# A change to a kernel

A Trainium2 kernel in Tile for eight cores. Each change is traced through the code before it is run; then its result is given, and at the end why.

## The inputs

From the reference program:

~~~python
D_MODEL = 1024
BATCH = 1
SEQ = 256
DEPTH = 2
GRID_W = 64
CTX_LEN = 256
N_MOD = 9
RET_HEADS = 4
RET_DK = 256
RET_DV = 512
RET_CHUNK = 128
ATT_HEADS = 8
ATT_KV_HEADS = 2
ATT_HD = 128
Q_BLOCK = 128
FFN_DIM = 2816
ROPE_THETA = 10000.0
EPS = 1e-6
N_RET = (DEPTH + 1) // 2
N_ATT = DEPTH // 2
ADA_SCALE = 0.5
kernel_name = "hybrid_retention_gqa_macaron_dit"
F32 = jnp.float32
_drawn_inputs = setup_float32
def setup_float32(seed: int = 0) -> dict:
    key = jax.random.key(0)
    ks = jax.random.split(key, 20)
    D = D_MODEL
    nrm = lambda k, shp, fan: jax.random.normal(k, shp, F32) * fan ** -0.5
    ret_in = RET_HEADS * (2 * RET_DK + 2 * RET_DV)
    att_in = (ATT_HEADS + 2 * ATT_KV_HEADS) * ATT_HD
    base = jnp.log(-jnp.log1p(-(2.0 ** (-5.0 - jnp.arange(RET_HEADS, dtype=F32)))))
    return {
        "x": jax.random.normal(ks[0], (BATCH, SEQ, D), F32),
        "c": jax.random.normal(ks[1], (BATCH, D), F32),
        "ctx": jax.random.normal(ks[2], (BATCH, CTX_LEN, D), F32),
        "c_ctx": jax.random.normal(ks[3], (D,), F32),
        "ada_w": nrm(ks[4], (DEPTH, D, N_MOD * D), D) * ADA_SCALE,
        "ada_b": 0.01 * jax.random.normal(ks[5], (DEPTH, N_MOD * D), F32),
        "norm_g": 1.0 + 0.02 * jax.random.normal(ks[6], (DEPTH, 3, D), F32),
        "ffn_w1": nrm(ks[7], (DEPTH, 2, D, 2 * FFN_DIM), D),
        "ffn_w2": nrm(ks[8], (DEPTH, 2, FFN_DIM, D), FFN_DIM),
        "ret_w_in": nrm(ks[9], (N_RET, D, ret_in), D),
        "ret_w_out": nrm(ks[10], (N_RET, RET_HEADS * RET_DV, D), RET_HEADS * RET_DV),
        "ret_decay_f": base[None] + 0.01 * jax.random.normal(ks[11], (N_RET, RET_HEADS), F32),
        "ret_decay_b": base[None] + 0.01 * jax.random.normal(ks[12], (N_RET, RET_HEADS), F32),
        "att_w_qkv": nrm(ks[13], (N_ATT, D, att_in), D),
        "att_w_o": nrm(ks[14], (N_ATT, ATT_HEADS * ATT_HD, D), ATT_HEADS * ATT_HD),
        "att_q_gain": 1.0 + 0.02 * jax.random.normal(ks[15], (N_ATT, ATT_HD), F32),
        "att_k_gain": 1.0 + 0.02 * jax.random.normal(ks[16], (N_ATT, ATT_HD), F32),
        "final_g": 1.0 + 0.02 * jax.random.normal(ks[17], (D,), F32),
    }
def setup_float32(seed=0):
    import zlib
    import numpy as np
    out = dict(_drawn_inputs(seed))
    spreads = {}
    factors = {'ada_b': 4.237, 'norm_g': 5.705, 'att_q_gain': 8.0, 'att_k_gain': 8.0, 'final_g': 2.869}
    for name, (base, spread) in spreads.items():
        noise = np.random.default_rng([zlib.crc32(name.encode()), seed]).standard_normal(out[name].shape)
        drawn = base * np.exp(spread * noise) if base else spread * noise
        out[name] = __import__('jax').numpy.asarray(drawn.astype(out[name].dtype))
    for name, factor in factors.items():
        out[name] = (out[name] * factor).astype(out[name].dtype)
    return out
def setup_inputs():
    return {k: jnp.asarray(v).astype(jnp.bfloat16) for k, v in setup_float32(0).items()}
~~~

## The kernel

This version passes the check below. Parts that the changes do not touch are left out, as marked.

~~~python
import numpy as np
import concourse.bass as bass
from concourse import mybir
BF = mybir.dt.bfloat16
F16 = mybir.dt.float16
F32 = mybir.dt.float32
ALU = mybir.AluOpType
AF = mybir.ActivationFunctionType
ALL = ("core_a", "core_b", "hbm")
T = 256
EPS = 1e-6
HSC = 2.0 ** -5
OSC = 2.0 ** -8
def input_shard_spec():
    return {
        "x": (None, None, ALL),
        "ctx": (None, None, ALL),
        "c": (None, ALL),
        "c_ctx": (ALL,),
        "ada_w": (None, ALL, None),
        "norm_g": (None, None, ALL),
        "final_g": (ALL,),
# ... lines 23 to 45 left out
class Order:
    def __init__(self):
        self.now, self.gens, self.flags = 0.0, [], {}
    def spawn(self, gen, prio, ready=None, flag=None):
        self.gens.append([self.now if ready is None else ready, prio, gen, flag, False])
    def set_prio(self, prio):
        self.cur[1] = prio
    def up(self, name):
        return name in self.flags and self.flags[name] <= self.now
    def raise_flag(self, name, after=0.0):
        self.flags[name] = self.now + after
    def run(self):
        while self.gens:
            best = None
            for g in self.gens:
                t = g[0]
                if g[3] is not None:
                    if g[3] not in self.flags:
                        continue
                    t = max(t, self.flags[g[3]])
                key = (max(t, self.now), g[1] - 100 * g[4])
                if best is None or key < best[0]:
                    best = (key, g)
            assert best is not None, [(g[1], g[3]) for g in self.gens]
            (t, _), g = best
            self.now = t
            self.cur = g
            try:
                r = next(g[2])
            except StopIteration:
                self.gens.remove(g)
                continue
            self.now += r[0]
            g[0] = self.now + r[1]
            g[3] = r[2] if len(r) > 2 else None
            g[4] = len(r) > 3
def kernel(tc, ins, outs):
    nc = tc.nc
    with tc.manual_schedule():
        _kernel(tc, nc, ins, outs[0])
def _kernel(tc, nc, ins, out):
    V, S, G, PE, SP = nc.vector, nc.scalar, nc.gpsimd, nc.tensor, nc.sync
# ... lines 88 to 97 left out
    GRP = [list(range(8))]
    MM = 0.125
    with tc.sbuf_pool(name="w", bufs=1) as wp, tc.sbuf_pool(name="st", bufs=1) as st, \
            tc.sbuf_pool(name="tmp", bufs=2) as tp, \
            tc.psum_pool(name="ps", bufs=6) as pp, tc.psum_pool(name="pt", bufs=2) as pq:
        def psum(w=512, dt=F32):
            return pp.tile([128, w], dt, name="ps", tag="ps")
        def psmall(w, dt=F32):
            return pq.tile([128, w], dt, name="pt", tag="pt")
        NR = 29
        rows = st.tile([64, 128], BF, name="rows")
        V.memset(rows[0:2, :], 0.0)
        xin = [st.tile([128, 2, 128], BF, name=f"xin{s}") for s in range(2)]
        ids = st.tile([128, 256], F16, name="ids")
        dec = st.tile([128, 2], BF, name="dec")
        pm = st.tile([128, 8], F32, name="pm")
        ident, rotm = ids[:, 0:128], ids[:, 128:256]
        ada = [wp.tile([128, 9 * 1024], BF, name=f"ada{l}") for l in range(2)]
        w1 = [[None, None], [None, None]]
        w2 = [[None, None], [None, None]]
        for l, f in ((0, 0), (0, 1), (1, 0)):
            w1[l][f] = wp.tile([128, 8, 704], BF, name=f"w1_{l}{f}")
            w2[l][f] = wp.tile([128, 3, 1024], BF, name=f"w2_{l}{f}")
        wri = wp.tile([128, 8, 1024], BF, name="wri")
        wro = wp.tile([128, 2, 1024], BF, name="wro")
        cs = st.tile([128, 2, 256], F16, name="cs")
        ccol = st.tile([128, 2], BF, name="ccol")
        dtab = st.tile([128, 3, 512], BF, name="dtab")
        zero1 = st.tile([128, 1], F32, name="zero1")
        V.memset(zero1[:], 0.0)
        dum = st.tile([128, 1], F32, name="dum")
# ... lines 129 to 141 left out
        S.dma_start(out=dec[:, 1:2], in_=ins["ret_decay_b"][:, :].to_broadcast([128, 1]))
        S.dma_start(out=dtab[:, 2, :], in_=d_dm[:, :])
        SP.dma_start(out=rows[26:27, :], in_=ins["final_g"][:].unsqueeze(0))
        SP.dma_start(out=rows[27:28, :], in_=ins["att_q_gain"][:, :])
        SP.dma_start(out=rows[28:29, :], in_=ins["att_k_gain"][:, :])
        pend = []
        def load(dst, src, depth=2, after=None):
            i = SP.dma_start(out=dst, in_=src)
            if after is not None or len(pend) >= depth:
                tc.add_manual_dep(i.ins, after.ins.name if after is not None else pend[-depth], mybir.DependencyInfo(
                    mybir.DependencyClass.Sync, mybir.DependencyReason.DATA), reason="pace the weight loads")
            pend.append(i.ins.name)
        def load_w1(l, f, gs=(0, 1), khs=(0, 1), after=None):
            v = ins["ffn_w1"][l, f, :, :].rearrange("(k p) (g n) -> p k g n", p=128, g=2)
            for g in gs:
                for kh in khs:
                    load(w1[l][f][:, 4 * kh:4 * kh + 4, 352 * g:352 * g + 352],
                         v[:, 4 * kh:4 * kh + 4, g, bass.ds(pid * 352, 352)],
                         after=after)
        def load_w2(l, f, after=None):
            v = ins["ffn_w2"][l, f, :, :]
            load(w2[l][f][:, 0:2, :], v[0:256, :].rearrange("(k p) n -> p k n", p=128), after=after)
            load(w2[l][f][0:96, 2, :], v[256:352, :])
        def load_ret():
            v = ins["ret_w_in"][0, :, :].rearrange("(k p) n -> p k n", p=128)
            hd = pid // 2
            load(wri[:, :, 256:512], v[:, :, bass.ds(hd * 256 + 1024, 256)])
            load(wri[:, :, 0:256], v[:, :, bass.ds(hd * 256, 256)])
            load(wri[:, :, 512:768], v[:, :, bass.ds(pid * 256 + 2048, 256)])
            load(wri[:, :, 768:1024], v[:, :, bass.ds(pid * 256 + 4096, 256)])
            load(cs[:], d_ret[:, :, :])
        load_w1(0, 0, gs=(0,), khs=(0,))
        def load_ada(l, j0, j1):
            for j in range(j0, j1):
                load(ada[l][:, 1024 * j:1024 * j + 1024], ins["ada_w"][l, :, 1024 * j:1024 * j + 1024])
        def early_loads(after):
            load_w2(0, 0, after=after)
            load_ada(0, 3, 9)
            load_ret()
            load(pm[:], d_pid[bass.ds(pid, 1), :, :].rearrange("o p f -> (o p) f"))
            load(wro[:], ins["ret_w_out"][0, :, :].rearrange("(k p) n -> p k n", p=128))
            load_w1(0, 1)
            load_w2(0, 1)
            load_ada(1, 0, 9)
            load_w1(1, 0)
            load_w2(1, 0)
        lt = wp.tile([128, 8192], BF, name="wri2", tag="wri")
        wqk = lt[:, 0:3072].rearrange("p (k n) -> p k n", k=8)
        wao = lt[:, 3072:4096]
        csa = st.tile([128, 2, 256], F32, name="csa", tag="csa")
        lt = wp.tile([128, 9 * 1024], BF, name="late", tag="ada0")
        w1[1][1] = lt[:, 0:5632].rearrange("p (k n) -> p k n", k=8)
        w2[1][1] = lt[:, 5632:8704].rearrange("p (k n) -> p k n", k=3)
        def late_loads():
            v = ins["att_w_qkv"][0, :, :].rearrange("(k p) n -> p k n", p=128)
            kv = pid // 4
            load(wqk[:, :, 128:256], v[:, :, bass.ds(kv * 128 + 1024, 128)])
            load(wqk[:, :, 256:384], v[:, :, bass.ds(kv * 128 + 1280, 128)])
            load(wqk[:, :, 0:128], v[:, :, bass.ds(pid * 128, 128)])
            load(wao, ins["att_w_o"][0, :, :])
            load(csa[:], d_att[:, :, :])
            load_w1(1, 1)
            load_w2(1, 1)
        H = [st.tile([128, 8, T + 1], F16, name=f"H{s}") for s in range(2)]
        R = [st.tile([128, 8, T], F16, name=f"R{s}") for s in range(2)]
        FO = R[1]
        NSUM = 14
        SU = [st.tile([128, 8, 2], F32, name=f"SU{i}") for i in range(NSUM)]
        MJ = [(0, 0, 3), (0, 3, 9), (1, 0, 9)]
        RM = [st.tile([128, 8, 2 * (j1 - j0)], F32, name=f"RM{i}") for i, (l, j0, j1) in enumerate(MJ)]
        nsum = [0]
        od = Order()
        ones_b = st.tile([128, 1], BF, name="ones_b")
        V.memset(ones_b[:], 1.0)
        cols = st.tile([128, NR], F32, name="cols")
        identb = st.tile([128, 128], BF, name="identb")
        sc4 = st.tile([128, 4], BF, name="sc4")
        scf = st.tile([128, 2], F32, name="scf")
# ... lines 220 to 223 left out
        X = [st.tile([128, T], F32, name=f"X{s}") for s in range(2)]
        mod = st.tile([128, 18, 2], F32, name="mod")
        gsc = st.tile([128, 6, 2], F32, name="gsc")
        gat = st.tile([128, 6, 2], F32, name="gat")
        gw = st.tile([128, 6], F32, name="gw")
        V.memset(gw[:], 0.5)
        V.memset(gw[:, 1:5:3], 1.0)
        with tc.collective(replica_groups=GRP, shared_outs=[t[:] for t in H + R + SU + RM], sems=44) as cc:
            sems = list(cc.sems)
            def gather(dst, src):
                sem = sems.pop(0)
                inc = cc.remote_dma_broadcast_einops(dst, src, remote_sem=sem, repeat="R p f -> S p R f")
                cc.wait_inc(sem, inc, acquire=[dst])
            def alltoall(dst, src):
                sem = sems.pop(0)
                inc = cc.remote_dma_broadcast_einops(dst, src, remote_sem=sem, rearrange="R p S f -> S p R f")
                cc.wait_inc(sem, inc, acquire=[dst])
            def modulation(i):
                l, j0, j1 = MJ[i]
                n = j1 - j0
                p = psmall(32 * n)
                for j in range(j0, j1):
                    for r in range(8):
                        o = (j - j0) * 8 + r
                        PE.matmul(p[:, 4 * o:4 * o + 4], lhsT=ada[l][:, 1024 * j + 128 * r:1024 * j + 128 * r + 128],
                                  rhs=sc4[:], start=True, stop=True)
                    if i:
                        yield (0.5, 0.0)
                lo = tp.tile([128, 8 * n, 2], F32, name="mlo", tag="mlo", bufs=1)
                src = tp.tile([128, 8, 2 * n], F32, name="msrc", tag=f"msrc{i}", bufs=1)
                pv = p[:].rearrange("p (o q) -> p o q", q=4)
                V.tensor_copy(lo[:], pv[:, :, 2:4])
                w = V.tensor_tensor(src[:].rearrange("p r (j s) -> p r j s", s=2),
                                pv[:, :, 0:2].rearrange("p (j r) s -> p r j s", r=8),
                                lo[:].rearrange("p (j r) s -> p r j s", r=8), op=ALU.add)
                alltoall(RM[i][:], src[:])
                if i == 0:
                    load_w1(0, 0, gs=(0,), khs=(1,), after=w)
                    load_w1(0, 0, gs=(1,))
                yield (0.0, 2.0)
                mj = mod[:, 9 * l + j0:9 * l + j1, :]
                V.tensor_reduce(mj, RM[i][:].rearrange("p r (j s) -> p j s r", s=2), axis=mybir.AxisListType.X, op=ALU.add)
                V.tensor_tensor(mj, mj, cols[:, 2 + 9 * l + j0:2 + 9 * l + j1].unsqueeze(2).to_broadcast([128, n, 2]),
                                op=ALU.add)
                sets = {0: ((0, 1),), 1: ((1, 3),), 2: ((3, 6),)}[i]
                for k, e in sets:
                    V.scalar_tensor_tensor(gsc[:, k:e, :], mod[:, 3 * k + 1:3 * e:3, :], 1.0,
                                           cols[:, 20 + k:20 + e].unsqueeze(2).to_broadcast([128, e - k, 2]),
                                           op0=ALU.add, op1=ALU.mult)
                    V.tensor_tensor(gat[:, k:e, :], mod[:, 3 * k + 2:3 * e:3, :],
                                    gw[:, k:e].unsqueeze(2).to_broadcast([128, e - k, 2]), op=ALU.mult)
                od.raise_flag(f"mod{i}")
            nhalf = st.tile([128, 2], F32, name="nhalf")
            V.memset(nhalf[:], -0.5)
            epst = {}
            def eps_tile(v):
                if v not in epst:
                    epst[v] = st.tile([128, 1], F32, name=f"eps{len(epst)}")
                    V.memset(epst[v][:], v)
                return epst[v][:]
            for e in (EPS * HSC * HSC / 8, EPS * OSC * OSC / 2, EPS):
                eps_tile(e)
            def rsqrt(v, name, dt=F16):
                r = st.tile([128, 2], dt, name=name)
                G.tensor_tensor(r[:], v, nhalf[:], op=ALU.pow)
                return r
            def bcast_tok(r, n, name):
                pb = psmall(128 * n)
                for b in range(n):
                    PE.matmul(pb[:, 128 * b:128 * b + 128], lhsT=r[:, b:b + 1].to_broadcast([128, 128]),
                              rhs=ident, start=True, stop=True)
                rb = tp.tile([128, 128 * n], F32, name=name, tag="rb%d" % n, bufs=4)
                S.activation(rb[:], pb[:], AF.Copy)
                return rb
            def send_sums(sq_list, scale, eps):
# ... lines 299 to 305 left out
                own = st.tile([128, 2], F32, name=f"own{i}")
# ... lines 307 to 312 left out
            def token_total(i, masked=False):
                tot = st.tile([128, 2], F32, name=f"tot{i}")
                src = SU[i][:].rearrange("p r b -> p b r")
                if masked:
                    sel = st.tile([128, 2, 8], F32, name=f"sel{i}")
                    V.tensor_tensor(sel[:], src, pm[:].unsqueeze(1).to_broadcast([128, 2, 8]), op=ALU.mult)
                    src = sel[:]
                V.tensor_reduce(tot[:], src, axis=mybir.AxisListType.X, op=ALU.add)
                return tot
            def norm(s, n):
                src = tp.tile([128, T + 1], F16, name="hsrc", tag="hsrc%d" % s)
                if n:
                    S.activation(src[:, 0:T], X[s][:], AF.Copy, scale=gsc[:, n, s:s + 1])
                else:
                    w = V.tensor_scalar(src[:, 0:T], X[s][:], gsc[:, n, s:s + 1], None, op0=ALU.mult)
                    if s == 0:
                        early_loads(w)
                i = 9 * (n // 3) + 3 * (n % 3)
                V.tensor_copy(src[:, T:T + 1], mod[:, i, s:s + 1])
                gather(H[s][:], src[:])
                key = f"rbc{s}{n}"
                res[key] = []
                if n:
                    sq = tp.tile([128, T], BF, name="xsq", tag="xsq")
                    S.activation(sq[:], X[s][:], AF.Square)
                    od.spawn(close(key, sq, None), -100, ready=od.now + 2.5)
                    yield (0.0, 5.0)
                else:
                    od.spawn(close(key, None, first_sums[s]), -100, ready=od.now + 2.0)
                    yield (0.0, 3.5)
                return key
            res = {}
            def close(key, sq, i):
                if sq is not None:
                    i = norm_sums(sq)
                    yield (0.1, 2.4)
                tot = token_total(i)
                r = rsqrt(tot[:], f"r{i}")
                yield (0.0, 1.1)
                res[key] += [r, bcast_tok(r, 2, "rbc")]
                od.raise_flag(key, 0.4)
            first_sums = {}
            def norm_sums(sq):
                return send_sums([sq[:]], HSC * HSC / 1024.0, EPS * HSC * HSC / 8)
            def reduce_add(s, n, pe=False):
                g = gat[:, n, s:s + 1]
                if pe:
                    p = psum(T)
                    for k in range(8):
                        PE.matmul(p[:], lhsT=ident, rhs=R[s][:, k, :], start=(k == 0), stop=(k == 7))
                    V.scalar_tensor_tensor(X[s][:], p[:], g, X[s][:], op0=ALU.mult, op1=ALU.add)
                    return
                a = tp.tile([128, 4, T], F16, name="ra", tag="ra", bufs=1)
                b = tp.tile([128, 2, T], F16, name="rb_", tag="rb_", bufs=1)
                V.tensor_tensor(a[:], R[s][:, 0:4, :], R[s][:, 4:8, :], op=ALU.add)
                V.tensor_tensor(b[:], a[:, 0:2, :], a[:, 2:4, :], op=ALU.add)
                for h in range(2):
                    V.scalar_tensor_tensor(X[s][:], b[:, h, :], g, X[s][:], op0=ALU.mult, op1=ALU.add)
            def project_out(s, lhs, rhs, scale=None):
                n = len(lhs)
                src = tp.tile([128, 8, T], F16, name="ysrc", tag="ysrc", bufs=1)
                ps = []
                for q in range(4):
                    p = psum(512)
                    ps.append(p)
                    for a in range(n - 1):
                        PE.matmul(p[:, 0:T], lhsT=lhs[a](2 * q), rhs=rhs[a], start=(a == 0), stop=False)
                    yield ((n - 1) * MM, 0.0)
                sc = None
                for q in range(4):
                    p = ps[q]
                    PE.matmul(p[:, 0:T], lhsT=lhs[n - 1](2 * q), rhs=rhs[n - 1], start=False, stop=True)
                    for a in range(n):
                        PE.matmul(p[:, T:2 * T], lhsT=lhs[a](2 * q + 1), rhs=rhs[a], start=(a == 0), stop=(a == n - 1))
                    if scale is not None and sc is None:
                        yield (0.0, 0.0, scale[0])
                        sc = scale[1][0]
                    dst = src[:, 2 * q:2 * q + 2, :]
                    pv = p[:].rearrange("p (d t) -> p d t", d=2)
                    if sc is not None:
                        V.tensor_tensor(dst, pv, sc[:].unsqueeze(1).to_broadcast([128, 2, T]), op=ALU.mult)
                    elif q == 1:
                        V.tensor_copy(dst, pv)
                    else:
                        S.activation(dst, pv, AF.Copy)
                    yield ((n + 1) * MM, 0.0)
                alltoall(R[s][:], src[:])
            def ffn(s, l, f, fin):
                a_sb = tp.tile([128, 3, T], F16, name="a_sb", tag="a_sb")
                HT = ((0, 128), (1, 128), (2, 96))
                pend_, late = [], []
                def evacuate(ht, hp, acc):
                    rbc = res[fin][1]
                    tg = tp.tile([128, T], F32, name="tg", tag="tg", bufs=3)
                    tu = tp.tile([128, T], F16, name="tu", tag="tu", bufs=3)
                    bb = tp.tile([128, 2], F32, name="bb", tag="bb", bufs=3)
                    V.tensor_tensor(tg[0:hp, :], acc[0][0:hp, 0:T], rbc[0:hp, :], op=ALU.mult)
                    S.activation(bb[0:hp, 0:1], acc[0][0:hp, T:T + 1], AF.Copy)
                    S.activation(tg[0:hp, :], tg[0:hp, :], AF.Silu, bias=bb[0:hp, 0:1])
                    V.tensor_tensor(tu[0:hp, :], acc[1][0:hp, 0:T], rbc[0:hp, :], op=ALU.mult)
                    S.activation(bb[0:hp, 1:2], acc[1][0:hp, T:T + 1], AF.Copy)
                    if late:
                        late.pop()()
                    late.append(lambda: V.scalar_tensor_tensor(a_sb[0:hp, ht, :], tu[0:hp, :], bb[0:hp, 1:2],
                                                               tg[0:hp, :], op0=ALU.add, op1=ALU.mult))
                for ht, hp in HT:
                    acc = []
                    for g in range(2):
                        p = psum(T + 1)
                        c0 = 352 * g + 128 * ht
                        for k in range(8):
                            PE.matmul(p[0:hp, :], lhsT=w1[l][f][:, k, c0:c0 + hp], rhs=H[s][:, k, :],
                                      start=(k == 0), stop=(k == 7))
                        acc.append(p)
                        yield (8 * MM, 0.0)
                    pend_.append((ht, hp, acc))
                    if ht and not od.up(fin):
                        yield (0.0, 0.0, fin)
                    while pend_ and od.up(fin):
                        evacuate(*pend_.pop(0))
                late.pop()()
                yield (0.0, 1.2)
                W = w2[l][f]
                yield from project_out(s, [lambda o, ht=ht, hp=hp: W[0:hp, ht, 128 * o:128 * o + 128] for ht, hp in HT],
                                       [a_sb[0:hp, ht, :] for ht, hp in HT])
            def values(s, W, c0, width, r, name, v):
                pb = psum(width)
                for k in range(8):
                    PE.matmul(pb[:], lhsT=H[s][:, k, T:T + 1].to_broadcast([128, 128]),
                              rhs=W[:, k, c0:c0 + width], start=(k == 0), stop=(k == 7))
                bv = tp.tile([128, width], F32, name="bv", tag="bv")
                S.activation(bv[:], pb[:], AF.Copy)
                rf = tp.tile([128, 2], F32, name="rf", tag="rf", bufs=4)
                V.tensor_copy(rf[:], r[:])
                yield (8 * MM * width / 256, 0.0)
                for b in range(2):
                    p = psum(width)
                    for k in range(8):
                        PE.matmul(p[:], lhsT=H[s][:, k, 128 * b:128 * b + 128], rhs=W[:, k, c0:c0 + width],
                                  start=(k == 0), stop=(k == 7))
                    V.scalar_tensor_tensor(v[:, b, :], p[:], rf[:, b:b + 1], bv[:], op0=ALU.mult, op1=ALU.add)
                    yield (8 * MM * width / 256, 0.0)
            def proj_mm(s, W, c0):
                p = psum(T + 1)
                for k in range(8):
                    PE.matmul(p[:], lhsT=W[:, k, c0:c0 + 128], rhs=H[s][:, k, :], start=(k == 0), stop=(k == 7))
                return p
            def proj_ev(p, rbc):
                u = tp.tile([128, T], F32, name="pu", tag="pu", bufs=3)
                b = tp.tile([128, 1], F32, name="pb", tag="pb", bufs=8)
                V.tensor_tensor(u[:], p[:, 0:T], rbc[:], op=ALU.mult)
                S.activation(b[:], p[:, T:T + 1], AF.Copy)
                return u, b
            mxx = st.tile([128, 2, 256], F32, name="mxx")
            mxc = st.tile([128, 2, 256], F32, name="mxc")
            def masks():
                lnk = float(np.log(OSC / 16.0))
                lg = st.tile([128, 2], F32, name="lg")
                bias = st.tile([128, 3], F32, name="mbias")
                nlb = st.tile([128, 1], F32, name="nlb")
                V.memset(bias[:, 2:3], lnk)
                e = [tp.tile([128, 512], F32, name=f"e{i}", tag=("ra", "sg")[i], bufs=1) for i in range(2)]
                S.activation(lg[:], dec[:], AF.Exp)
                V.tensor_scalar(lg[:], lg[:], -1.0, None, op0=ALU.mult)
                V.tensor_scalar(bias[:, 0:2], lg[:], 256.0, lnk, op0=ALU.mult, op1=ALU.add)
                V.tensor_scalar(nlb[:], lg[:, 1:2], -1.0, None, op0=ALU.mult)
                fx, fc = mxx[:].rearrange("p i t -> p (i t)"), mxc[:].rearrange("p i t -> p (i t)")
                S.activation(fc, dtab[:, 2, :], AF.Exp, scale=lg[:, 0:1], bias=bias[:, 0:1])
                S.activation(e[1][:], dtab[:, 2, :], AF.Exp, scale=nlb[:], bias=bias[:, 1:2])
                d0, d1, d2 = dtab[:, 0, :], dtab[:, 1, :], dtab[:, 2, :]
                V.tensor_scalar(d0, d2, 0.0, 1e30, op0=ALU.is_lt, op1=ALU.mult)
                V.tensor_scalar(d1, d2, 0.0, 1e30, op0=ALU.is_gt, op1=ALU.mult)
                V.tensor_tensor(d0, d0, d2, op=ALU.max)
                V.scalar_tensor_tensor(d1, d2, -1.0, d1, op0=ALU.mult, op1=ALU.max)
                S.activation(fx, d0, AF.Exp, scale=lg[:, 0:1], bias=bias[:, 2:3])
                S.activation(e[0][:], d1, AF.Exp, scale=lg[:, 1:2], bias=bias[:, 2:3])
                S.activation(dum[:], zero1[:], AF.Silu)
                def add():
                    V.tensor_tensor(fx, fx, e[0][:], op=ALU.add)
                    V.tensor_tensor(fc, fc, e[1][:], op=ALU.add)
                return add
            ret_k, ret_v = {}, {}
            def retention(s, fin):
                qk, rbc = [], None
                for nm, c0 in (("k", 256), ("q", 0)):
                    ps = []
                    for i in range(2):
                        ps.append(proj_mm(s, wri, c0 + 128 * i))
                        yield (8 * MM, 0.0)
                    if rbc is None:
                        yield (0.0, 0.0, fin)
                        r, rbc = res[fin]
                    d = tp.tile([128, 2, T], F16, name=f"ret_{nm}{s}", tag=f"ret_{nm}{s}", bufs=1)
                    for i in range(2):
                        u, b = proj_ev(ps[i], rbc)
                        S.activation(d[:, i, :], u[:], AF.Identity, bias=b[:])
                    if s == 0:
                        w = tp.tile([128, 2, T], F16, name=f"rot_{nm}", tag=f"rot_{nm}", bufs=1)
                        m = [tp.tile([128, 2, T], F16, name=f"rm{i}", tag=f"rm{i}", bufs=1) for i in range(2)]
                        cos, sin = cs[:, 0, :], cs[:, 1, :]
                        V.tensor_tensor(m[0][:], d[:], cos.unsqueeze(1).to_broadcast([128, 2, T]), op=ALU.mult)
                        V.tensor_tensor(m[1][:], d[:], sin.unsqueeze(1).to_broadcast([128, 2, T]), op=ALU.mult)
                        V.tensor_tensor(w[:, 0, :], m[0][:, 0, :], m[1][:, 1, :], op=ALU.subtract)
                        V.tensor_tensor(w[:, 1, :], m[0][:, 1, :], m[1][:, 0, :], op=ALU.add)
                        d = w
                    qk.append(d)
                ret_k[s], q = qk
                ret_v[s] = tp.tile([128, 2, 256], F16, name=f"ret_v{s}", tag=f"ret_v{s}", bufs=1)
                yield from values(s, wri, 512, 256, r, f"ret_v{s}", ret_v[s])
                od.raise_flag(f"retkv{s}", 0.5)
                sg = tp.tile([128, 2, T], F32, name="sg", tag="sg", bufs=1)
                for i in range(2):
                    p = proj_mm(s, wri, 768 + 128 * i)
                    u, b = proj_ev(p, rbc)
                    S.activation(sg[:, i, :], u[:], AF.Silu, bias=b[:])
                    yield (8 * MM, 0.0)
                blocks = [(1, i, mxc if s == 0 else mxx) for i in range(2)]
                if s == 0:
                    blocks = [(0, i, mxx) for i in range(2)] + blocks
                P = []
                for (ks, i, M) in blocks:
                    p = psum(T)
                    for d in range(2):
                        PE.matmul(p[:], lhsT=ret_k[ks][:, d, 128 * i:128 * i + 128], rhs=q[:, d, :],
                                  start=(d == 0), stop=(d == 1))
                    t = tp.tile([128, T], F16, name="rP", tag="rP", bufs=4)
                    V.tensor_tensor(t[:], p[:], M[:, i, :], op=ALU.mult)
                    P.append(t)
                yield (2 * len(blocks) * MM, 0.6, None, True)
                go = tp.tile([128, 2, T], F16, name="go", tag="go", bufs=1)
                sqs = []
                for d in range(2):
                    p = psum(T)
                    for a, (ks, i, M) in enumerate(blocks):
                        PE.matmul(p[:], lhsT=ret_v[ks][:, i, 128 * d:128 * d + 128], rhs=P[a][:],
                                  start=(a == 0), stop=(a == len(blocks) - 1))
                    sq = tp.tile([128, T], BF, name="osq", tag="osq")
                    S.activation(sq[:], p[:], AF.Square)
                    sqs.append(sq[:])
                    V.tensor_tensor(go[:, d, :], p[:], sg[:, d, :], op=ALU.mult)
                yield (2 * len(blocks) * MM, 0.9, None, True)
                i = send_sums(sqs, 1.0 / 512.0, EPS * OSC * OSC / 2)
                sc_ = {}
                def close_o():
                    tot = token_total(i, masked=True)
                    ro = rsqrt(tot[:], f"r{i}")
                    yield (0.0, 1.1)
                    sc_[0] = bcast_tok(ro, 2, "rob")
                    od.raise_flag(f"rob{s}", 0.3)
                od.spawn(close_o(), -100, ready=od.now + 2.4)
                yield (0.2, 1.8)
                yield from project_out(s, [lambda o, k=k: wro[:, k, 128 * o:128 * o + 128] for k in range(2)],
                                       [go[:, k, :] for k in range(2)], scale=(f"rob{s}", sc_))
            gains = {"q": cols[:, 27:28], "k": cols[:, 28:29]}
            kall = st.tile([128, 512], F16, name="kall")
            att_v = [st.tile([128, 2, 128], F16, name=f"att_v{s}") for s in range(2)]
            def headnorm(p, rbc, gain, dst, rope, name):
                u, b = proj_ev(p, rbc)
                sq = tp.tile([128, T], BF, name="hsq", tag="hsq")
                S.activation(sq[:], u[:], AF.Square, bias=b[:])
                gb = tp.tile([128, 1], F32, name="gb", tag="gb", bufs=3)
                V.tensor_tensor(gb[:], b[:], gain, op=ALU.mult)
                w = tp.tile([128, T], F32, name="hw", tag="hw", bufs=2)
                S.activation(w[:], u[:], AF.Identity, scale=gain, bias=gb[:])
                yield (0.0, 1.2)
                p = psmall(2)
                for a in range(2):
                    PE.matmul(p[:, a:a + 1], lhsT=sq[:, 128 * a:128 * a + 128], rhs=ones_b[:], start=True, stop=True)
                tot = st.tile([128, 2], F32, name=name + "_t")
                S.activation(tot[:], p[:], AF.Identity, scale=1.0 / 128.0, bias=eps_tile(EPS))
                r = rsqrt(tot[:], name)
                yield (0.1, 1.0)
                rb = bcast_tok(r, 2, "hrb")
                if not rope:
                    V.tensor_tensor(dst, w[:], rb[:], op=ALU.mult)
                    yield (0.1, 0.7)
                else:
                    wn = tp.tile([128, T], F16, name="wn", tag="wn")
# ... lines 591 to 594 left out
                    m0 = tp.tile([128, T], F32, name="am0", tag="am0", bufs=1)
                    m1 = tp.tile([128, T], F32, name="am1", tag="am1", bufs=1)
# ... lines 597 to 600 left out
                od.raise_flag(name)
            def att_ctx(fin):
                p = proj_mm(1, wqk, 128)
                yield (8 * MM, 0.0)
                yield (0.0, 0.0, fin)
                r, rbc = res[fin]
                od.spawn(headnorm(p, rbc, gains["k"], kall[:, 256:512], False, "ak1"), -100)
                yield from values(1, wqk, 256, 128, r, "att_v1", att_v[1])
                od.raise_flag("av1", 0.5)
            def attention(fin):
                q = tp.tile([128, T], F16, name="att_q", bufs=1)
# ... lines 612 to 625 left out
                ISQ = 128.0 ** -0.5
                pT = tp.tile([128, 4, T], F16, name="pT", bufs=1)
                pes = []
                for b in range(2):
                    p = psum(512)
                    PE.matmul(p[:], lhsT=q[:, 128 * b:128 * b + 128], rhs=kall[:], start=True, stop=True)
                    mx = tp.tile([128, 1], F32, name="mx")
                    V.tensor_reduce(mx[:], p[:], axis=mybir.AxisListType.X, op=ALU.max)
                    V.tensor_scalar(mx[:], mx[:], -ISQ, None, op0=ALU.mult)
                    pe_ = tp.tile([128, 512], F16, name="pe_")
                    rs = tp.tile([128, 1], F32, name="rs")
                    S.activation(pe_[:], p[:], AF.Exp, bias=mx[:], scale=ISQ, accum_out=rs[:])
                    pes.append((pe_, rs))
                for b in range(2):
                    pe_, rs = pes[b]
                    V.reciprocal(rs[:], rs[:])
                    V.tensor_scalar(pe_[:], pe_[:], rs[:], None, op0=ALU.mult)
                    pt = psum(512, F16)
                    for a in range(4):
                        PE.transpose(pt[:, 128 * a:128 * a + 128], pe_[:, 128 * a:128 * a + 128], ident)
                    V.tensor_copy(pT[:, :, 128 * b:128 * b + 128], pt[:].rearrange("p (a t) -> p a t", a=4))
                S.activation(dum[:], zero1[:], AF.Silu)
                po = psum(T)
                for a in range(4):
                    PE.matmul(po[:], lhsT=att_v[a // 2][:, a % 2, :], rhs=pT[:, a, :], start=(a == 0), stop=(a == 3))
                o = tp.tile([128, T], F16, name="att_o", bufs=1)
                S.activation(o[:], po[:], AF.Copy)
                src = tp.tile([128, 8, T], F16, name="ysrc", tag="ysrc", bufs=1)
                for q4 in range(4):
                    p = psum(512)
                    for d in range(2):
                        o_ = 2 * q4 + d
                        PE.matmul(p[:, T * d:T * d + T], lhsT=wao[:, 128 * o_:128 * o_ + 128], rhs=o[:],
                                  start=True, stop=True)
                    dst, pv = src[:, 2 * q4:2 * q4 + 2, :], p[:].rearrange("p (d t) -> p d t", d=2)
                    if q4 % 2:
                        V.tensor_copy(dst, pv)
                    else:
                        S.activation(dst, pv, AF.Copy)
                alltoall(R[0][:], src[:])
            A2A = 3.2
            def stream(s):
                p = 1 - s
                fin = yield from norm(s, 0)
                yield from ffn(s, 0, 0, fin)
                yield (0.0, A2A, "mod1", True)
                od.set_prio(2 + p)
                reduce_add(s, 0)
                fin = yield from norm(s, 1)
                if s == 0:
                    yield (0.0, 0.0, "retkv1")
                yield from retention(s, fin)
                if s == 0:
                    late_loads()
                yield (0.0, A2A, None, True)
                od.set_prio(4 + p)
                reduce_add(s, 1)
                fin = yield from norm(s, 2)
                yield from ffn(s, 0, 1, fin)
                yield (0.0, A2A, "mod2", True)
                od.set_prio(6 + p)
                reduce_add(s, 2)
                fin = yield from norm(s, 3)
                yield from ffn(s, 1, 0, fin)
                yield (0.0, A2A, None, True)
                od.set_prio(8 + p)
                reduce_add(s, 3)
                fin = yield from norm(s, 4)
                if s == 1:
                    yield from att_ctx(fin)
                    return
                yield from attention(fin)
                yield (0.0, A2A, None, True)
                reduce_add(0, 4, pe=True)
                fin = yield from norm(0, 5)
                yield from ffn(0, 1, 1, fin)
                yield (0.0, A2A, None, True)
                reduce_add(0, 5, pe=True)
                sq = tp.tile([128, T], BF, name="xsq", tag="xsq")
                S.activation(sq[:], X[0][:], AF.Square)
                xf = tp.tile([128, T], F16, name="xf", bufs=1)
                fgs = st.tile([128, 1], F32, name="fgs")
                V.tensor_scalar(fgs[:], cols[:, 26:27], HSC, None, op0=ALU.mult)
                S.activation(xf[:], X[0][:], AF.Copy, scale=fgs[:])
                pf = psum(T, F16)
                for b in range(2):
                    PE.transpose(pf[:, 128 * b:128 * b + 128], xf[:, 128 * b:128 * b + 128], ident)
                fsrc = tp.tile([128, T], F16, name="fsrc", bufs=1)
                V.tensor_copy(fsrc[:], pf[:])
                gather(FO[:], fsrc[:])
                i = norm_sums(sq)
                tot = token_total(i)
                rf = rsqrt(tot[:], f"r{i}", F32)
                for b in range(2):
                    ob = tp.tile([128, 8, 128], BF, name="ob")
                    src = FO[:].rearrange("p r (b f) -> p b r f", b=2)[:, b]
                    if b:
                        V.tensor_scalar(ob[:], src, rf[:, b:b + 1], None, op0=ALU.mult)
                    else:
                        S.activation(ob[:], src, AF.Copy, scale=rf[:, b:b + 1])
                    (SP if b else S).dma_start(out=out[0, 128 * b:128 * b + 128, :],
                                               in_=ob[:].rearrange("p r f -> p (r f)"))
            m0 = modulation(0)
            next(m0)
            add_masks = masks()
            for s in (1, 0):
                px = psmall(256, BF)
                for b in range(2):
                    PE.transpose(px[:, 128 * b:128 * b + 128], xin[s][:, b, :], identb[:])
                V.tensor_copy(X[s][:], px[:])
                sq = tp.tile([128, T], BF, name="xsq", tag="xsq")
                V.tensor_tensor(sq[:], X[s][:], X[s][:], op=ALU.mult)
                first_sums[s] = sq
            pr = psmall(64, BF)
            PE.transpose(pr[:, 0:NR], rows[0:NR, :], identb[0:NR, 0:NR])
            V.tensor_copy(cols[:], pr[:, 0:NR])
            V.tensor_scalar(cols[:, 20:26], cols[:, 20:26], HSC, None, op0=ALU.mult)
            for s in (1, 0):
                first_sums[s] = norm_sums(first_sums[s])
            warm = psum(512)
            for i in range(14):
                PE.matmul(warm[:], lhsT=identb[:], rhs=ada[0][:, 0:512], start=True, stop=True)
            for _ in m0:
                pass
            od.now = 9.0
            od.spawn(stream(1), 0)
            od.spawn(stream(0), 1)
            def late_masks():
                add_masks()
                yield (0.0, 0.0)
            od.spawn(late_masks(), 4, ready=11.0)
            od.spawn(modulation(1), -1, ready=19.0)
            od.spawn(modulation(2), -1, ready=58.0)
            od.run()
~~~

## The check

Each version is built for the chip and then run in the instruction-level simulator with its race detector on. The run must end, and the outputs must be finite and agree with the reference within bounds. A version can fail by a data race, a semaphore race, a deadlock, NaN or inf, wrong values, a read of memory that it has not written, or a refusal by the build. The simulator fills memory that was never written with NaN and refuses most reads of bytes that still belong to an earlier tile. Tile gives a tile its slot at its first write; tiles of one tag take their slots in the order in which the code first writes them, while other ready work may be reordered; a deadlock over slots is found when the kernel is built.

## Change 1, to the kernel above

~~~diff
--- before.py
+++ after.py
@@ -145,7 +145,7 @@
         SP.dma_start(out=rows[27:28, :], in_=ins["att_q_gain"][:, :])
         SP.dma_start(out=rows[28:29, :], in_=ins["att_k_gain"][:, :])
         pend = []
-        def load(dst, src, depth=2, after=None):
+        def load(dst, src, depth=3, after=None):
             i = SP.dma_start(out=dst, in_=src)
             if after is not None or len(pend) >= depth:
                 tc.add_manual_dep(i.ins, after.ins.name if after is not None else pend[-depth], mybir.DependencyInfo(
@@ -372,21 +372,21 @@
                 n = len(lhs)
                 src = tp.tile([128, 8, T], F16, name="ysrc", tag="ysrc", bufs=1)
                 ps = []
+                sc = None
+                if scale is not None:
+                    yield (0.0, 0.0, scale[0], True)
+                    sc = scale[1][0]
                 for q in range(4):
                     p = psum(512)
                     ps.append(p)
                     for a in range(n - 1):
                         PE.matmul(p[:, 0:T], lhsT=lhs[a](2 * q), rhs=rhs[a], start=(a == 0), stop=False)
-                    yield ((n - 1) * MM, 0.0)
-                sc = None
+                    yield ((n - 1) * MM, 0.0, None, True)
                 for q in range(4):
                     p = ps[q]
                     PE.matmul(p[:, 0:T], lhsT=lhs[n - 1](2 * q), rhs=rhs[n - 1], start=False, stop=True)
                     for a in range(n):
                         PE.matmul(p[:, T:2 * T], lhsT=lhs[a](2 * q + 1), rhs=rhs[a], start=(a == 0), stop=(a == n - 1))
-                    if scale is not None and sc is None:
-                        yield (0.0, 0.0, scale[0])
-                        sc = scale[1][0]
                     dst = src[:, 2 * q:2 * q + 2, :]
                     pv = p[:].rearrange("p (d t) -> p d t", d=2)
                     if sc is not None:
@@ -395,7 +395,7 @@
                         V.tensor_copy(dst, pv)
                     else:
                         S.activation(dst, pv, AF.Copy)
-                    yield ((n + 1) * MM, 0.0)
+                    yield ((n + 1) * MM, 0.0, None, True)
                 alltoall(R[s][:], src[:])
             def ffn(s, l, f, fin):
                 a_sb = tp.tile([128, 3, T], F16, name="a_sb", tag="a_sb")
@@ -426,7 +426,7 @@
                         acc.append(p)
                         yield (8 * MM, 0.0)
                     pend_.append((ht, hp, acc))
-                    if ht and not od.up(fin):
+                    if not od.up(fin):
                         yield (0.0, 0.0, fin)
                     while pend_ and od.up(fin):
                         evacuate(*pend_.pop(0))
@@ -471,7 +471,12 @@
                 bias = st.tile([128, 3], F32, name="mbias")
                 nlb = st.tile([128, 1], F32, name="nlb")
                 V.memset(bias[:, 2:3], lnk)
-                e = [tp.tile([128, 512], F32, name=f"e{i}", tag=("ra", "sg")[i], bufs=1) for i in range(2)]
+                e = [tp.tile([128, 512], F32, name=f"e{i}", tag=("ra", "pT")[i], bufs=1) for i in range(2)]
+                d0, d1, d2 = dtab[:, 0, :], dtab[:, 1, :], dtab[:, 2, :]
+                V.tensor_scalar(d0, d2, 0.0, 1e30, op0=ALU.is_lt, op1=ALU.mult)
+                V.tensor_scalar(d1, d2, 0.0, 1e30, op0=ALU.is_gt, op1=ALU.mult)
+                V.tensor_tensor(d0, d0, d2, op=ALU.max)
+                V.scalar_tensor_tensor(d1, d2, -1.0, d1, op0=ALU.mult, op1=ALU.max)
                 S.activation(lg[:], dec[:], AF.Exp)
                 V.tensor_scalar(lg[:], lg[:], -1.0, None, op0=ALU.mult)
                 V.tensor_scalar(bias[:, 0:2], lg[:], 256.0, lnk, op0=ALU.mult, op1=ALU.add)
@@ -479,11 +484,6 @@
                 fx, fc = mxx[:].rearrange("p i t -> p (i t)"), mxc[:].rearrange("p i t -> p (i t)")
                 S.activation(fc, dtab[:, 2, :], AF.Exp, scale=lg[:, 0:1], bias=bias[:, 0:1])
                 S.activation(e[1][:], dtab[:, 2, :], AF.Exp, scale=nlb[:], bias=bias[:, 1:2])
-                d0, d1, d2 = dtab[:, 0, :], dtab[:, 1, :], dtab[:, 2, :]
-                V.tensor_scalar(d0, d2, 0.0, 1e30, op0=ALU.is_lt, op1=ALU.mult)
-                V.tensor_scalar(d1, d2, 0.0, 1e30, op0=ALU.is_gt, op1=ALU.mult)
-                V.tensor_tensor(d0, d0, d2, op=ALU.max)
-                V.scalar_tensor_tensor(d1, d2, -1.0, d1, op0=ALU.mult, op1=ALU.max)
                 S.activation(fx, d0, AF.Exp, scale=lg[:, 0:1], bias=bias[:, 2:3])
                 S.activation(e[0][:], d1, AF.Exp, scale=lg[:, 1:2], bias=bias[:, 2:3])
                 S.activation(dum[:], zero1[:], AF.Silu)
@@ -493,7 +493,7 @@
                 return add
             ret_k, ret_v = {}, {}
             def retention(s, fin):
-                qk, rbc = [], None
+                rbc = None
                 for nm, c0 in (("k", 256), ("q", 0)):
                     ps = []
                     for i in range(2):
@@ -515,12 +515,16 @@
                         V.tensor_tensor(w[:, 0, :], m[0][:, 0, :], m[1][:, 1, :], op=ALU.subtract)
                         V.tensor_tensor(w[:, 1, :], m[0][:, 1, :], m[1][:, 0, :], op=ALU.add)
                         d = w
-                    qk.append(d)
-                ret_k[s], q = qk
-                ret_v[s] = tp.tile([128, 2, 256], F16, name=f"ret_v{s}", tag=f"ret_v{s}", bufs=1)
-                yield from values(s, wri, 512, 256, r, f"ret_v{s}", ret_v[s])
-                od.raise_flag(f"retkv{s}", 0.5)
-                sg = tp.tile([128, 2, T], F32, name="sg", tag="sg", bufs=1)
+                    if nm == "q":
+                        q = d
+                        break
+                    ret_k[s] = d
+                    ret_v[s] = tp.tile([128, 2, 256], F16, name=f"ret_v{s}", tag=f"ret_v{s}", bufs=1)
+                    yield from values(s, wri, 512, 256, r, f"ret_v{s}", ret_v[s])
+                    od.raise_flag(f"retkv{s}", 0.5)
+                    if s == 1:
+                        od.set_prio(3.5)
+                sg = tp.tile([128, 2, T], F16, name="sg", tag="sg", bufs=2)
                 for i in range(2):
                     p = proj_mm(s, wri, 768 + 128 * i)
                     u, b = proj_ev(p, rbc)
@@ -535,18 +539,18 @@
                     for d in range(2):
                         PE.matmul(p[:], lhsT=ret_k[ks][:, d, 128 * i:128 * i + 128], rhs=q[:, d, :],
                                   start=(d == 0), stop=(d == 1))
-                    t = tp.tile([128, T], F16, name="rP", tag="rP", bufs=4)
+                    t = tp.tile([128, T], F16, name="rP", tag="rP", bufs=6)
                     V.tensor_tensor(t[:], p[:], M[:, i, :], op=ALU.mult)
                     P.append(t)
                 yield (2 * len(blocks) * MM, 0.6, None, True)
-                go = tp.tile([128, 2, T], F16, name="go", tag="go", bufs=1)
+                go = tp.tile([128, 2, T], F16, name="go", tag="go", bufs=2)
                 sqs = []
                 for d in range(2):
                     p = psum(T)
                     for a, (ks, i, M) in enumerate(blocks):
                         PE.matmul(p[:], lhsT=ret_v[ks][:, i, 128 * d:128 * d + 128], rhs=P[a][:],
                                   start=(a == 0), stop=(a == len(blocks) - 1))
-                    sq = tp.tile([128, T], BF, name="osq", tag="osq")
+                    sq = tp.tile([128, T], BF, name="osq", tag="osq", bufs=4)
                     S.activation(sq[:], p[:], AF.Square)
                     sqs.append(sq[:])
                     V.tensor_tensor(go[:, d, :], p[:], sg[:, d, :], op=ALU.mult)
@@ -665,30 +669,30 @@
                 alltoall(R[0][:], src[:])
             A2A = 3.2
             def stream(s):
-                p = 1 - s
+                first = 1 - s
                 fin = yield from norm(s, 0)
                 yield from ffn(s, 0, 0, fin)
                 yield (0.0, A2A, "mod1", True)
-                od.set_prio(2 + p)
+                od.set_prio(2 + first)
                 reduce_add(s, 0)
                 fin = yield from norm(s, 1)
                 if s == 0:
                     yield (0.0, 0.0, "retkv1")
                 yield from retention(s, fin)
-                if s == 0:
+                if s == 1:
                     late_loads()
                 yield (0.0, A2A, None, True)
-                od.set_prio(4 + p)
+                od.set_prio(4 + s)
                 reduce_add(s, 1)
                 fin = yield from norm(s, 2)
                 yield from ffn(s, 0, 1, fin)
                 yield (0.0, A2A, "mod2", True)
-                od.set_prio(6 + p)
+                od.set_prio(6 + s)
                 reduce_add(s, 2)
                 fin = yield from norm(s, 3)
                 yield from ffn(s, 1, 0, fin)
                 yield (0.0, A2A, None, True)
-                od.set_prio(8 + p)
+                od.set_prio(8 - s)
                 reduce_add(s, 3)
                 fin = yield from norm(s, 4)
                 if s == 1:
@@ -727,7 +731,6 @@
                                                in_=ob[:].rearrange("p r f -> p (r f)"))
             m0 = modulation(0)
             next(m0)
-            add_masks = masks()
             for s in (1, 0):
                 px = psmall(256, BF)
                 for b in range(2):
@@ -742,8 +745,9 @@
             V.tensor_scalar(cols[:, 20:26], cols[:, 20:26], HSC, None, op0=ALU.mult)
             for s in (1, 0):
                 first_sums[s] = norm_sums(first_sums[s])
+            add_masks = masks()
             warm = psum(512)
-            for i in range(14):
+            for i in range(7):
                 PE.matmul(warm[:], lhsT=identb[:], rhs=ada[0][:, 0:512], start=True, stop=True)
             for _ in m0:
                 pass
@@ -754,6 +758,6 @@
                 add_masks()
                 yield (0.0, 0.0)
             od.spawn(late_masks(), 4, ready=11.0)
-            od.spawn(modulation(1), -1, ready=19.0)
+            od.spawn(modulation(1), -1, ready=23.0)
             od.spawn(modulation(2), -1, ready=58.0)
             od.run()
~~~

### Trace

1. Hunks in order.
 - `load` pacing depth goes from 2 to 3 (SP queue only).
 - `project_out` waits for `scale[0]` before taking any bank, and its yields get the fourth element `True` (tag "ps", 6 banks).
 - `ffn` waits for `fin` after `ht` 0.
 - `masks`: `e[1]` moves from tag "sg" to "pT"; the `d0`/`d1` lines move up.
 - `retention`: values come before q; stream 1 sets priority 3.5; `sg` becomes F16 with 2 bufs.
 - `rP` 4 to 6 bufs, `go` 1 to 2, `osq` 2 to 4.
 - `stream`: priorities change; `late_loads()` moves to stream 1.
 - `masks()` is called later, `warm` has 7 matmuls, `modulation(1)` is ready at 23.0.

2. Pacing. `pend[-depth]` is read only when `after` is not given and `len(pend) >= 3`, so the index is valid. The edge points to an earlier SP DMA, so it makes no cycle. It only throttles.

3. `masks`. `d0` and `d1` read `dtab[:, 2, :]`, loaded by `S.dma_start(out=dtab[:, 2, :], ...)`; nothing in the lines they now precede writes dtab. The activations on `d0`, `d1` still follow. `e[1]` is 512 x 4 = 2048 bytes; `pT` is 4 x 256 x 2 = 2048 with `bufs=1`. The last read of `e[1]` is in `add()`, spawned ready at 11.0. Both streams sleep from 9.0 to 12.5 after `norm`, so `late_masks` runs at about 11.0, ahead of the first `reduce_add` (tag "ra") and long before attention's `pT`.

4. Does stream 1's `late_loads` write over "wri" while stream 0 still needs it? `wri2` takes tag "wri", one slot, and its first write is safe if it comes after every access of `wri` in code order. `Order` by hand:
 - Both streams reach `ffn` at 12.5; stream 1 (priority 0) runs 6 groups to 18.5, then is ready at 19.7.
 - Stream 0 does ht 0 to 20.5. Stream 1's `project_out` takes 4 x 0.25 + 4 x 0.5 = 3.0, to 23.5.
 - `modulation(1)` runs six 0.5 steps to 26.5 and raises `mod1` at 28.5.
 - Stream 1 does `norm` 1 at 28.5, ready 33.5. Stream 0 finishes its `project_out` at 34.7, ready 37.9.
 - Stream 1 does k to 36.7, then values with stream 0's reduce/norm at 38.7 (ready 43.7); `retkv1` is up at 40.2, priority 3.5; q to 41.7, gate to 43.7.
 - At 43.7 stream 0 (priority 3) wins: k, values, q, gate to 52.7. That gate is the last read of `wri` by stream 0.
 - Score and output phases interleave: stream 0 at 52.7 and 54.3, stream 1 at 53.7 and 55.3.
 - `modulation(2)` holds 58.0 to 62.5; stream 0 projects to 64.5, stream 1 to 66.5, and only then comes `late_loads()`.

 So all reads of `wri` precede. The "ada0" slot is read last by `modulation(1)` at 26.5 and is also free. These times are `Order`'s own fixed numbers, so the code order is the same on every run and core.

5. Slots in that interleaving.
 - `sg`: stream 1's (about 43) and stream 0's (about 52) are both live, 2 slots.
 - `rP`: 4 for stream 0, then 2 for stream 1 before stream 0's are read: 6.
 - `go`: two live. `osq`: two written at 54.3, two at 55.3, first read by `send_sums` at 56.2: 4.

 Every new count meets its peak exactly. `rot_*` and `rm*` are used only by stream 0. `rb2` has 4: `rbc11` is last read by 43.7, before the two `rob` tiles.

6. Could two `project_out` calls hold 8 of 6 banks? Each holds 4 from its first loop. With `True`, the running one has priority p - 100, so an ordinary stream cannot enter. A stream waiting on a `rob` flag also has `True` and could cut in if its priority were lower. Stream 0 (-97) goes at 62.5 with stream 1 still at 3.5 without `True`; stream 1 then starts at 64.5, when stream 0 is past it, sleeping through the exchange until 67.7. In the first FFN, stream 0's `project_out` (31.7 to 34.7, -99) meets no `rob` waiter. Later layers have no scale. An `ffn` group adds at most 2 open banks: 4 + 2 = 6, and `evacuate` comes before its next allocation. No cycle over banks.

7. `ffn` wait. `if not od.up(fin): yield (0.0, 0.0, fin)` resumes only when the flag time has passed, so `evacuate` finds `res[fin][1]` written by `close`. `late` holds one closure at most per stream; `tg` needs own, new and the other stream's: 3 slots.

8. Cross-core reuse. `gather(H[s])` still comes after `reduce_add` on `R[s]`, which waits for every core's `alltoall`; each of those comes after that core's matmuls on `H[s]`. q, k, values and gate all read `H[s]` ahead of `project_out`, so reordering within `retention` keeps this. Collective calls are no more in number, and `sems.pop(0)` follows one common order.

9. Operands. `sg` F16 is written by ScalarE and read by VectorE from SBUF with one PSUM input `p`; only one tensor input is PSUM. Values are a Silu of normalised projections, within F16 range, and the products go to F16 already. `q = d; break` gives the rotated tile for stream 0; `ret_k[1]`, `ret_v[1]` are written before `retkv1`, which stream 0 awaits.

10. Space, in bytes per partition with 32-byte padding.
 - wp: 36864 + 33792 + 18432 + 16384 + 4096 = 109568.
 - st, printed tiles: about 37504.
 - tp, printed tiles after the change: about 65536, of which the growth is rP 1024 + go 1024 + osq 1024 = 3072; `sg` stays 2048, "pT" stays 2048.

 Sum 212608 against 208 KiB = 212992, the usable size the Trainium skill gives as approximate. About 384 bytes remain; the left-out lines may hold small tiles. The printed total fits, narrowly.

11. `masks()` after `norm_sums`, 7 warm matmuls: `warm` is never read, `ada[0]` 0:512 was loaded for `modulation(0)`. No new reader of unwritten bytes.

12. Weighing. No fault follows from the printed lines. The riskiest new access is `late_loads()` in stream 1 onto "wri" and "ada0"; `od.set_prio(3.5)` closes it by placing stream 0's retention ahead. The remaining doubt is the small SBUF margin at the build. The forecast is that the run ends with agreeing values.

Verdict before the run: it passes the check (chance of passing: 77 in 100).

### Result

The version passed the check.

## Why change 1 passed

A near version deadlocked:

~~~text
concourse.bass_interp.DeadlockException: Deadlock detected!
Tile go_1061 (needed by I-1069, InstTensorTensor from kernel.py::556) is waiting for a slot of tag 'go' (without tag= or offset=, a tile's tag is its name) of pool 'tmp' (bufs=1); all of that tag's slots are held by go_910.
If the tiles on a line above must be live at the same time, raise bufs= for their tag or give some of them another tag.
Core 0, ins I-1077, InstTensorTensor from kernel.py::556 deadlocked waiting for instruction I-1069, InstTensorTensor from kernel.py::556 to start in instruction I-1077
[cut]
~~~

From that version to this one (the hunks that bear on the fault; 6 others are left out):

~~~diff
--- before.py
+++ after.py
@@ -525,5 +525,5 @@
                     if s == 1:
                         od.set_prio(3.5)
-                sg = tp.tile([128, 2, T], F32, name="sg", tag="sg", bufs=1)
+                sg = tp.tile([128, 2, T], F16, name="sg", tag="sg", bufs=2)
                 for i in range(2):
                     p = proj_mm(s, wri, 768 + 128 * i)
@@ -540,9 +540,9 @@
                         PE.matmul(p[:], lhsT=ret_k[ks][:, d, 128 * i:128 * i + 128], rhs=q[:, d, :],
                                   start=(d == 0), stop=(d == 1))
-                    t = tp.tile([128, T], F16, name="rP", tag="rP", bufs=4)
+                    t = tp.tile([128, T], F16, name="rP", tag="rP", bufs=6)
                     V.tensor_tensor(t[:], p[:], M[:, i, :], op=ALU.mult)
                     P.append(t)
                 yield (2 * len(blocks) * MM, 0.6, None, True)
-                go = tp.tile([128, 2, T], F16, name="go", tag="go", bufs=1)
+                go = tp.tile([128, 2, T], F16, name="go", tag="go", bufs=2)
                 sqs = []
                 for d in range(2):
@@ -551,5 +551,5 @@
                         PE.matmul(p[:], lhsT=ret_v[ks][:, i, 128 * d:128 * d + 128], rhs=P[a][:],
                                   start=(a == 0), stop=(a == len(blocks) - 1))
-                    sq = tp.tile([128, T], BF, name="osq", tag="osq")
+                    sq = tp.tile([128, T], BF, name="osq", tag="osq", bufs=4)
                     S.activation(sq[:], p[:], AF.Square)
                     sqs.append(sq[:])
~~~

The easiest place to break is the overlap of the two retentions. `od.set_prio(3.5)`, which both versions have, lets stream 0 run ahead of stream 1. By `Order`'s numbers for this version, stream 0 then waits at 45.8 for its `rbc01` flag, which `close` raises for 46.7, so stream 1 writes its `rP` tiles at 45.8 and its `go` at 47.7. Stream 1's `project_out` starts at 55.4. Stream 0, at -97 against -96.5, writes its `go` at about 56.3, when that projection has issued only its first loop and its `q` 0. So two `go` tiles are live, and `bufs=2` holds them.

The near version had `bufs=1` on that line. Its message says `go_1061`, needed by I-1069, waits for the slot held by `go_910`, and that I-1077 waits for I-1069 to start. Counted from the last hunk's header, `kernel.py::556` is the line `V.tensor_tensor(go[:, d, :], ...)`, so I-1069 is the first write of the second `go` tile. The reads that would free `go_910` are matmuls of a `project_out`, some of them likely issued later. Why they cannot run ahead is likely the queues and banks behind the stalled VectorE write; the message does not print that link.

The rule comes from the message and the code: tiles live at once under one tag need that many slots. By the same order only `go` needs its new count. Stream 1's `sg` and `rP` tiles have their last reads issued at 47.7 and its `osq` tiles at 49.2, if `send_sums` reads them there, while stream 0 first writes its own from 52.4 on, so the old counts of 1, 4 and 2 would hold them. The message, as far as it is printed, names only `go`; whether the others would block alone is not run.

On a chip. No chip run of this version is shown, and a pass in the simulator leaves that open.

The trace in hindsight. The forecast was right. Step 5's count of two live `go` tiles decided it, and that count stands. Step 4 is false from 41.7 on: it leaves out the 0.1 that `close` takes there and, above all, stream 0's wait for `rbc01` from 45.8 to 46.7, in which stream 1 writes its scores. Stream 1's `late_loads()` comes at about 58.6, still after stream 0's last read of `wri` at 53.4, so the conclusion of step 4 holds. Step 5 is false where it says that every new count meets its peak: on the recounted order `sg`, `rP` and `osq` peak at 1, 4 and 2. Step 6 is false in its order too: stream 1 projects first, from 55.4, and stream 0's `go` phase adds 2 banks to its 4, which still fits 6. The recount gives the same bytes: 109568 for the weights and 65536 for the temporaries. Step 10 took the `st` total from printed tiles only, so its 384 bytes of margin rested on left-out lines; the accepted build settles that the pools fit. Step 9's F16 range was a guess, settled for these inputs by the agreeing values. Step 5 left `send_sums`, partly left out, as the reader of `osq`.

To carry over. When a priority change lets two streams interleave the same phase, walk the issue order by hand and count, for each shared tag, the tiles live at once (written, and their last read not yet issued); `bufs` must reach the peak of that count where the reads that would free a slot cannot run ahead of the stalled write.
